# A change to a kernel

A Trainium2 kernel in raw Bass. Each change is traced through the code before it is run; then its result is given, and at the end why.

## The inputs

From the reference program:

~~~python
D_MODEL = 1024
BATCH = 1
SEQ = 512
DEPTH = 2
N_MIXERS = 2
PLE_DIM = 256
CONV_DIM = D_MODEL
CONV_WIDTH = 31
HEAD_DIM = 64
HEADS_PER_GROUP = 8
DILATION_GROUPS = ((128, 1), (512, 4), (2048, 16))
N_GROUPS = len(DILATION_GROUPS)
QKV_DIM = N_GROUPS * HEADS_PER_GROUP * HEAD_DIM
ATTN_OUT_DIM = HEADS_PER_GROUP * HEAD_DIM
BLOCK = 128
ROPE_THETA = 500000.0
ROT_DIM = HEAD_DIM // 4
EPS = 1e-6
NEG_INF = -1e30
N_CONV_LAYERS = (DEPTH + 1) // 2
N_ATTN_LAYERS = DEPTH // 2
OUT_SCALE = (2.0 * DEPTH) ** -0.5
PLE_SCALE = 0.5
DEPTH_2 = 1
CHUNK = 64
ATT_HEADS = 8
ATT_KV_HEADS = 2
ATT_HEAD_DIM = 64
IDX_HEADS = 8
IDX_HEAD_DIM = 64
TOPK_MAX = 256
Q_BLOCK = 128
MLSTM_HEADS = 4
MLSTM_QK_DIM = 64
MLSTM_V_DIM = 128
CONV_WIDTH_2 = 4
MIX_A = ATT_HEADS * ATT_HEAD_DIM
MIX_B = MLSTM_HEADS * MLSTM_V_DIM
D_FF = 2816
D_IN = sum(SPLIT_WIDTHS)
_drawn_inputs = setup_inputs
def setup_inputs(seed=0):
    out = dict(first_inputs(seed))
    for name, value in second_inputs(seed + 1).items():
        if name != "x":
            out[name + "_2"] = value
    return out
def setup_inputs(seed=0):
    import zlib
    import numpy as np
    out = dict(_drawn_inputs(seed))
    spreads = {}
    factors = {'norm_g': 7.191,
     'conv_dw_b': 5.406,
     'conv_ln_g': 8.0,
     'conv_ln_b': 8.0,
     'attn_q_norm': 8.0,
     'attn_k_norm': 8.0,
     'ple_norm_g': 33.731,
     'ffn1_norm_2': 5.276,
     'mix_norm_2': 3.849,
     'q_norm_2': 94.389,
     'k_norm_2': 92.637,
     'idx_k_norm_2': 112.232,
     'conv_b_2': 28.871,
     'b_i_2': 200.0,
     'b_f_2': 39.472,
     'm_head_norm_2': 64.0,
     'ffn2_norm_2': 23.702}
    for name, (base, spread) in spreads.items():
        noise = np.random.default_rng([zlib.crc32(name.encode()), seed]).standard_normal(out[name].shape)
        drawn = base * np.exp(spread * noise) if base else spread * noise
        out[name] = __import__('jax').numpy.asarray(drawn.astype(out[name].dtype))
    for name, factor in factors.items():
        out[name] = (out[name] * factor).astype(out[name].dtype)
    return out
~~~

## The kernel

This version passes the check below. Parts that the changes do not touch are left out, as marked.

~~~python
from collections import defaultdict
from contextlib import ExitStack, contextmanager
import numpy as np
import concourse.bass as bass
from concourse import mybir
P = 128
S = 512
D = 1024
KC = D // P
RING = 4
AHEAD = 3
EPS = 1e-6
NEG = -1e30
TAKEN = -3e38
CONV_W = 31
D_FF = 2816
FF = D_FF // P
HEAD = 64
GROUPS = 3
TOPK = 128
MH = 4
# ... lines 22 to 31 left out
for _name, _n in (("norm_g0", 8), ("norm_g1", 8), ("ple_g0", 8), ("ple_g1", 8), ("taps", 8 * 32), ("ln_g", 8),
                  ("ln_b", 8), ("q_norm", 1), ("k_norm", 1), ("ffn1", 8), ("mix", 8), ("q_norm2", 1),
                  ("k_norm2", 1), ("idx_norm", 1), ("q_pair", 1), ("k_pair", 1), ("turn", 1), ("conv2", 4 * 4), ("conv2_b", 4), ("m_head", 4), ("ffn2", 8),
                  ("b_i", 1), ("b_f", 1), ("inv_freq", 1), ("eps", 1), ("w_mq", 4 * 64), ("w_mk", 4 * 64)):
    PARAMS[_name] = _at
    _at += _n
# ... lines 38 to 44 stand in the diff
TILES = (32, 4, 8, 8, 40, 4, 8, 2 * FF, 24, 28, 16, 4, 8, 2 * FF, 24)
TILES0 = [sum(TILES[:n]) for n in range(15)]
READ0 = [4 + sum(READS[:n]) for n in range(15)]
LAST = 14
# ... lines 49 to 59 left out
class Counts:
    def __init__(self):
        self.n, self.rate, self.i = defaultdict(int), {}, None
    def at(self, sem, off=0):
        v = self.n.get(sem, 0) + off
        if self.i is not None and self.rate.get(sem, 0):
# ... lines 66 to 69 left out
    def up(self, sem, by=1):
        self.n[sem] = self.n.get(sem, 0) + by
        return self.at(sem)
    @contextmanager
    def repeat(self, eng, times, rates):
        before = dict(self.n)
# ... lines 76 to 80 left out
        made = {s: v - before.get(s, 0) for s, v in self.n.items() if v != before.get(s, 0)}
# ... lines 82 to 109 left out
def build(nc, weights, x_in, ple_in, pos_in, params_in, consts_in, masks_in, out, spill):
    ctx = ExitStack()
    with ctx:
        def sb(name, shape, dt=F32):
            return ctx.enter_context(nc.sbuf_tensor(name, shape, dt))
        def sem(name):
            return ctx.enter_context(nc.semaphore(name))
        sb("edge", [P, LINE - LINE // 4])
        X = sb("X", [P, KC, S])
# ... lines 119 to 121 left out
        H_hi, H_lo = scope(("H_hi", [P, KC, S], F32R), ("H_lo", [P, KC, S], F32R))
# ... lines 123 to 126 left out
        w_raw = sb("w_raw", [P, RING, D])
        w_hi = sb("w_hi", [P, RING, D], F32R)
        w_lo = sb("w_lo", [P, RING, D])
        par = sb("par", [P, PARAM_ROW])
        con = sb("con", [P, NCONST])
        sq = sb("sq", [P, 2, S])
        tmp = sb("tmp", [P, 2, S])
        var = sb("var", [P, S])
        r0 = sb("r0", [P, S])
        rs = sb("rs", [P, S])
        rx = sb("rx", [P, S])
        ps = ctx.enter_context(nc.psum_tensor("ps", [P, 8, S], F32))
        def const(name, n=P):
            return con[:, CONSTS[name]:CONSTS[name] + n]
        def col(name, j=0, n=1):
            return par[:, PARAMS[name] + j:PARAMS[name] + j + n]
        ident = const("ident")
        ones = const("ones")
        head_ones = const("head_ones")
        with ExitStack() as s_first:
# ... lines 147 to 149 left out
            with ExitStack() as s_conv:
                cv_Y, cv_G, pl_raw, pl_hi, pl_lo = [s_conv.enter_context(nc.sbuf_tensor(n, [P, m, S], dt)) for n, m, dt in (
                    ("cv_Y", KC, F32), ("cv_G", KC, F32), ("pl_raw", 4, F32), ("pl_hi", 4, F32R), ("pl_lo", 4, F32R))]
                cv_sg, cv_a, cv_yh, cv_yl, cv_acc = scope(
# ... lines 154 to 165 left out
        with ExitStack() as s_mix:
# ... lines 167 to 173 left out
            with ExitStack() as s_ml:
                ml_U, ml_k, ml_m, ml_h, ml_EB, ml_cT = [s_ml.enter_context(nc.sbuf_tensor(n, sh, F32)) for n, sh in (
# ... lines 176 to 182 left out
        landed = [sem(f"landed{i}") for i in range(RING)]
        x_loaded = [sem(f"x_loaded{q}") for q in range(4)]
        par_loaded, late_loaded, con_loaded, ple_loaded, mask_loaded, pos_loaded = (sem(n) for n in (
            "par_loaded", "late_loaded", "con_loaded", "ple_loaded", "mask_loaded", "pos_loaded"))
# ... lines 187 to 189 left out
        lo_landed = [sem(f"lo_landed{i}") for i in range(RING)]
        tile_done = sem("tile_done")
        read_out = sem("read_out")
        ended = {e: sem(f"ended_{e}") for e in ("act", "dve", "pe", "pool")}
# ... lines 194 to 199 stand in the diff
        x_squared = sem("x_squared")
        x_summed = sem("x_summed")
        x_totalled = sem("x_totalled")
        x_new = sem("x_new")
# ... lines 204 to 213 left out
        split_lo = sem("split_lo")
# ... lines 215 to 257 left out
                if v and s not in (tile_done, read_out, "prep", "tile") and s not in landed + lo_landed:
# ... lines 259 to 306 left out
        def attention_over(k, chunk=(), unit=(), step=()):
            for kind, sems in (("chunk", chunk), ("unit", unit), ("step", step)):
                for s in sems:
                    k.n[s] = k.n.get(s, 0) + TIMES[kind]
        def bank_of(tile):
            return tile % 4
        def value_rows(c, g):
            return at_SG[:, c % 2, :] if g == 1 else tmp[:, 1, :]
        def slot_bank(j):
            return 7 * (j % 2)
        def chunk(t, j):
            return t[:, bass.ds(j, 1), :]
        def flat(ap):
# ... lines 320 to 327 stand in the diff
            n_tiles = sum(TILES)
            with sp.Fori(1, n_tiles // RING) as i:
                for u in range(RING):
                    sp.wait_ge(lo_landed[u], 16 * i)
                    sp.dma_start(w_raw[:, u, :], weights[RING * i + u]).then_inc(landed[u], 16)
            for n in range(n_tiles // RING * RING, n_tiles + AHEAD):
                sp.wait_ge(lo_landed[n % RING], 16 * (n // RING))
                sp.dma_start(w_raw[:, n % RING, :], weights[n % N_TILES]).then_inc(landed[n % RING], 16)
            for m in range(KC):
                sp.wait_ge(read_out, READ0[LAST] + m + 1)
                sp.dma_start(out[:, m:m + 1, :], X[:, m:m + 1, :]).then_inc(stored, 16)
            sp.wait_ge(stored, 16 * KC)
        @block.gpsimd
        def _(pool):
            def low(n):
# ... lines 343 to 348 stand in the diff
            pool.wait_ge(dve_out, PAIR_CLEARED)
            for c in range(4):
                for j in range(SLOTS):
                    if j in QK_TILES:
# ... lines 353 to 358 left out
                        for h in range(2):
                            for to, of in ((0, 8), (8, 0)):
                                pool.dma_start(at_pair[h * HEAD + to:h * HEAD + to + 8, n % 2, :],
                                               raw[h * HEAD + of:h * HEAD + of + 8, :]).then_inc(pair_loaded[n % 2], 16)
# ... lines 363 to 366 left out
        def _(act):
            k = Counts()
            k.up(x_summed)
            def link(instr):
                instr.then_inc(act_chain, 1)
# ... lines 372 to 386 stand in the diff
                n = k.n.get(sq_done, 0)
                if n >= 2:
                    act.wait_ge(sq_used, k.at(sq_done, -1))
                act.activation(sq[:, n % 2, :], src, ACT.Square).then_inc(sq_done, 1)
                k.up(sq_done)
            def logs():
                act.preload_act_table_set("natural_log_exp_and_others")
            def guess(bank, scale, made=None, times=1):
                made = x_totalled if made is None else made
                act.wait_ge(made, k.up(made, times))
                if k.n.get(r0_done, 0):
                    act.wait_ge(rs_done, k.at(r0_done))
                link(act.activation(r0[:, :], ps[:, bank, :], ACT.Ln, bias=col("eps"), scale=scale))
                act.activation(r0[:, :], r0[:, :], ACT.Exp, scale=-0.5).then_inc(r0_done, 1)
                k.up(r0_done)
            def guess_var():
                act.wait_ge(var_done, k.up(var_done))
                link(act.activation(r0[:, :], var[:, :], ACT.Ln))
                act.activation(r0[:, :], r0[:, :], ACT.Exp, scale=-0.5).then_inc(r0_done, 1)
                k.up(r0_done)
            def square_x(m, n=1):
                act.wait_ge(x_summed, k.at(x_summed))
                if k.n.get(r0_done, 0):
                    act.wait_ge(rs_done, k.at(r0_done))
                out_t = r0[:, :].rearrange("p (a s) -> p a s", a=1) if n == 1 else sq[:, 0:n, :]
                act.activation(out_t, X[:, m:m + n, :], ACT.Square).then_inc(x_squared, 1)
                k.up(x_squared)
                k.up(x_summed)
            def new_x(m, n, hi, gain, made):
                act.wait_ge(made, k.up(made))
                if hi is not None:
                    for j in range(m, m + n):
                        act.activation(hi[:, j, :], X[:, j, :], ACT.Copy, scale=col(gain, j)).then_inc(split_hi, 1)
                        k.up(split_hi)
                square_x(m, n)
            def split(dst, src_slot=None, src=None):
                act.wait_ge(tmp_done, k.up(tmp_done))
                copy(dst, tmp[:, src_slot, :] if src is None else src).then_inc(split_hi, 1)
# ... lines 425 to 430 left out
            def ple(hi, gain):
# ... lines 432 to 434 left out
                for u in range(KC):
                    k.up(tile_done)
                    act.wait_ge(read_out, k.up(read_out))
                    act.activation(sq[:, u % 2, :], tmp[:, u % 2, :], ACT.Sigmoid).then_inc(gated, 1)
# ... lines 439 to 442 left out
            def adds_to_x(parts, hi, gain, squared=True, between=None, keep=False):
                for u in range(KC):
                    for _ in range(parts):
                        prep()
                    if between is not None:
# ... lines 448 to 450 left out
                    if keep:
                        act.dma_start(spill[:, u:u + 1, :], X[:, u:u + 1, :]).then_inc(x_kept, 16)
            def ffn_up():
                logs()
                guess(4, 1.0 / D)
                with k.repeat(act, FF // 2, {scaled: 2, tmp_done: 2, gated: 2, split_hi: 2, **prep_rates(4)}) as i:
                    for j in range(2):
                        prep()
                        act.wait_ge(scaled, k.up(scaled))
                        act.activation(sq[:, j, :], sq[:, j, :], ACT.Silu).then_inc(gated, 1)
                        k.up(gated)
                        prep()
# ... lines 463 to 489 stand in the diff
            k.up(dve_out)
            def conv_gate(c):
                act.wait_ge(tile_done, CONV_DONE["s", c])
                act.activation(cv_sg[:, c % 2, :], ps[:, 2 * (c % 2) + 1, :], ACT.Sigmoid).then_inc(gated, 1)
                k.up(gated)
            conv_gate(0)
            for c in range(KC):
                prep()
                act.wait_ge(read_out, k.up(read_out))
                copy(cv_yh[:, c % 2, PAD:PAD + S], cv_a[:, c % 2, :]).then_inc(y_hi, 1)
# ... lines 500 to 502 left out
                for n, t in enumerate(DVE_TAPS[c][0:2]):
                    act.activation(cv_acc[:, n, t:S], cv_a[:, c % 2, 0:S - t], ACT.Copy if n else ACT.Identity,
                                   bias=0.0 if n else col("taps", 32 * c + CONV_W),
                                   scale=col("taps", 32 * c + CONV_W - 1 - t)).then_inc(taps_begun, 1)
# ... lines 507 to 511 left out
                act.wait_ge(tile_done, CONV_DONE["g", c])
# ... lines 513 to 520 left out
            def projected(t):
                act.wait_ge(tile_done, k.up(tile_done))
                for q in range(2):
# ... lines 524 to 526 left out
                    copy(dst, src).then_inc(read_out, 1)
# ... lines 528 to 722 left out
            for s_ in range(15):
# ... lines 724 to 745 left out
                if phase == 1 and h < MH:
                    act.wait_ge(diag_done, h + 1)
                    for b in range(NQ):
                        at = key_block(b)
                        last = act.activation(ml_E[:, at.start:at.start + P], ml_NMd[:, b, :], ACT.Exp,
                                              bias=ml_cT[:, b, h:h + 1])
                        if b < NQ - 1:
                            last = act.activation(ml_E[:, at.start + P:at.stop], ml_NM[:, P * (b + 1):S], ACT.Exp,
                                                  bias=ml_cT[:, b, h:h + 1])
# ... lines 755 to 778 left out
            for u in range(32):
# ... lines 780 to 793 left out
                if u - 1 in FILL and FILL[u - 1][0] != "pb":
                    kind, n = FILL[u - 1]
                    act.wait_ge(tile_done, TILES0[10] + FILL_NO[u - 1] + 1)
                    copy(mb[:, n, :] if kind == "gb" else gate_a(n), ps[:, FILL_NO[u - 1] % 2, :]).then_inc(read_out, 1)
# ... lines 798 to 808 left out
            act.dma_start(X[:, 0:4, :], spill[:, 0:4, :]).then_inc(x_back, 16)
# ... lines 810 to 815 left out
            for m in range(4):
                prep()
                act.wait_ge(tmp_done, k.up(tmp_done))
                copy(m_hi[:, 2 * m:2 * m + 2, :], mb[:, 2 * m:2 * m + 2, :]).then_inc(split_hi, 1)
                k.up(split_hi)
                if m == 1:
                    act.dma_start(X[:, 4:8, :], spill[:, 4:8, :]).then_inc(x_back, 16)
# ... lines 823 to 833 left out
        def _(dve):
            k = Counts()
            k.up(x_summed)
            def link(instr):
                instr.then_inc(dve_chain, 1)
                dve.wait_ge(dve_chain, k.up(dve_chain))
            def prep():
                k.up("prep")
# ... lines 842 to 850 stand in the diff
                link(dve.scalar_tensor_tensor(to[:, :], to[:, :], -0.5, var[:, :], ALU.mult, ALU.mult))
                dve.scalar_tensor_tensor(to[:, :], to[:, :], 1.5, r0[:, :], ALU.add, ALU.mult).then_inc(rs_done, 1)
                dve.wait_ge(rs_done, k.up(rs_done))
            def head_var(bank):
                dve.wait_ge(sq_used, k.up(sq_used))
                dve.scalar_tensor_tensor(var[:, :], ps[:, bank, :], 1.0 / HEAD, ex[:, :], ALU.mult, ALU.add)\
# ... lines 857 to 861 left out
            def sum_x(n=1):
                dve.wait_ge(x_squared, k.up(x_squared))
                for j in range(n):
                    src = r0[:, :] if n == 1 else sq[:, j, :]
                    instr = dve.tensor_tensor(var[:, :], var[:, :], src, ALU.add)
# ... lines 867 to 870 left out
            def split_x(m, n, hi, lo, gain):
                if hi is not None:
                    for j in range(m, m + n):
                        dve.wait_ge(split_hi, k.up(split_hi))
                        dve.scalar_tensor_tensor(lo[:, j, :], X[:, j, :], col(gain, j), hi[:, j, :].bitcast(F32),
                                                 ALU.mult, ALU.subtract).then_inc(split_lo, 1)
                        k.up(split_lo)
                sum_x(n)
            def add_x(m, n, src, scale, made):
                dve.scalar_tensor_tensor(X[:, m:m + n, :], src, scale, X[:, m:m + n, :], ALU.mult, ALU.add)\
                    .then_inc(made, 1)
                dve.wait_ge(made, k.up(made))
            def split(dst, src, hi):
                dve.wait_ge(split_hi, k.up(split_hi))
                dve.tensor_tensor(dst, src, hi.bitcast(F32), ALU.subtract).then_inc(split_lo, 1)
                k.up(split_lo)
            def normed(gain, hi=H_hi, lo=H_lo, between=()):
                for c in range(KC + 1):
                    if c < KC:
                        if c >= 2:
                            dve.wait_ge(split_lo, k.at(split_lo))
# ... lines 892 to 907 left out
                    dve.tensor_tensor(tmp[:, v, :], ps[:, bank_of(k.n["prep"] - AHEAD - 1), :], rx[:, :], ALU.mult)\
# ... lines 909 to 916 left out
            def adds_to_x(parts, scale, hi, lo, gain, squared=True, between=None, moved=()):
# ... lines 918 to 926 left out
                for u in range(KC):
                    bank = bank_of(k.n["prep"] - AHEAD) if parts == 1 else u % 4
# ... lines 929 to 933 left out
                    dve.wait_ge(tile_done, k.up(tile_done, parts))
# ... lines 935 to 939 left out
            def ffn_up():
                newton(4, 1.0 / D, rx)
                with k.repeat(dve, FF // 2, {scaled: 2, read_out: 2, tmp_done: 2, gated: 2, split_hi: 2, split_lo: 2,
                                             tile_done: 4, **prep_rates(4)}) as i:
                    for j in range(2):
                        prep()
                        dve.wait_ge(tile_done, k.up(tile_done))
                        dve.tensor_tensor(sq[:, j, :], ps[:, bank_of(k.n["prep"] - AHEAD - 1), :], rx[:, :],
                                          ALU.mult).then_inc(scaled, 1)
                        k.up(scaled)
                        prep()
                        dve.wait_ge(tile_done, k.up(tile_done))
                        dve.tensor_tensor(tmp[:, j, :], ps[:, bank_of(k.n["prep"] - AHEAD - 1), :], rx[:, :],
# ... lines 953 to 955 left out
                        dve.tensor_tensor(tmp[:, j, :], sq[:, j, :], tmp[:, j, :], ALU.mult).then_inc(tmp_done, 1)
                        k.up(tmp_done)
                        split(chunk(mid_lo, 2 * i + j), tmp[:, j:j + 1, :], chunk(mid_hi, 2 * i + j))
# ... lines 959 to 962 left out
            def ple_low(n):
                m = slice(2 * n, 2 * n + 2)
                dve.tensor_tensor(pl_lo[:, m, :], pl_raw[:, m, :], pl_hi[:, m, :].bitcast(F32), ALU.subtract)\
                    .then_inc(dve_out, 1)
# ... lines 967 to 976 stand in the diff
            for c in range(KC):
                dve.wait_ge(gated, k.up(gated))
                a = cv_a[:, c % 2, :]
                dve.tensor_tensor(a, ps[:, 2 * (c % 2), :], cv_sg[:, c % 2, :], ALU.mult).then_inc(read_out, 1)
# ... lines 981 to 986 left out
                for n, t in enumerate(DVE_TAPS[c]):
# ... lines 988 to 990 left out
                    w = col("taps", 32 * c + CONV_W - 1 - t)
# ... lines 992 to 1004 left out
                dve.wait_ge(tile_done, CONV_DONE["d", c])
                dve.tensor_tensor(cv_Y[:, c, :], cv_acc[:, 0, :], ps[:, 5, :], ALU.add).then_inc(y_done, 1)
# ... lines 1007 to 1084 left out
            for c in range(5):
                a = c - 1
                for j in range(SLOTS):
                    if c < 4 and j - 1 in SUM_SLOT:
                        head_var(1)
                    if a >= 0 and 0 <= j <= UNITS:
# ... lines 1091 to 1094 left out
                        if u >= 0:
                            st, probs = at_st[:, u % 4, :], unit_home(a, u)
                            link(dve.tensor_tensor_reduce(
                                out=probs[:, S:S + 2 * P], in0=ps[:, far_bank(a, u), 0:2 * P], in1=at_far[:, :],
                                scale=HEAD ** -0.5, scalar=TAKEN, op0=ALU.add, op1=ALU.max, accum_out=st[:, 3:4]))
# ... lines 1100 to 1205 left out
                link(dve.tensor_tensor(acc[:, b * P:(b + 1) * P], acc[:, b * P:(b + 1) * P], const("diag_block"), ALU.add))
# ... lines 1207 to 1363 left out
            for m in range(4):
# ... lines 1365 to 1370 left out
                dve.tensor_tensor(y, y, g, ALU.add).then_inc(tmp_done, 1)
                dve.wait_ge(tmp_done, k.up(tmp_done))
                split(m_lo[:, 2 * m:2 * m + 2, :], y, m_hi[:, 2 * m:2 * m + 2, :])
                dve.wait_ge(split_lo, k.at(split_lo))
# ... lines 1375 to 1386 left out
        def _(pe):
            k = Counts()
            k.up(x_summed)
            def tile(groups, arriving=None, room=None, between=None):
                s = k.n.get("tile", 0) % RING
                k.up("tile")
                pe.wait_ge(lo_landed[s], k.up(lo_landed[s], 16))
                for bank, first, last, blocks in groups:
                    if room is not None and bank in room:
                        pe.wait_ge(read_out, room[bank])
                    for n, (b, x_hi, x_lo) in enumerate(blocks):
                        if between is not None:
                            between(n)
                        if arriving is not None:
                            pe.wait_ge(split_lo, arriving[n])
                        wh = w_hi[:, s, b * P:(b + 1) * P]
                        wl = w_lo[:, s, b * P:(b + 1) * P].bitcast(F32R)
                        for q, (w, x) in enumerate(((wh, x_hi), (wh, x_lo), (wl, x_hi))):
                            mm = pe.matmul(ps[:, bank, :], w, x, start=first and n == 0 and q == 0,
                                           stop=last and n == len(blocks) - 1 and q == 2,
                                           skip_group_check=between is not None)
                mm.then_inc(tile_done, 1)
            def two_tiles(banks, hi, lo, arriving, order, first_done=None):
                slots = [(k.n["tile"] + n) % RING for n in range(2)]
                k.up("tile", 2)
                ready = [k.up(lo_landed[s], 16) for s in slots]
                for which, b in order:
                    if b == 0:
                        pe.wait_ge(lo_landed[slots[which]], ready[which])
                    pe.wait_ge(split_lo, arriving[b])
                    wh = w_hi[:, slots[which], b * P:(b + 1) * P]
                    wl = w_lo[:, slots[which], b * P:(b + 1) * P].bitcast(F32R)
                    for q, (w, x) in enumerate(((wh, hi), (wh, lo), (wl, hi))):
                        mm = pe.matmul(ps[:, banks[which], :], w, x[:, b, :], start=b == 0 and q == 0,
                                       stop=b == KC - 1 and q == 2, skip_group_check=True)
                    if b == KC - 1:
# ... lines 1423 to 1428 stand in the diff
                first, second = [(0, b) for b in range(KC)], [(1, b) for b in range(KC)]
                return first[:KC - late] + second[:filling] + first[KC - late:] + second[filling:]
            def arrivals(per=1):
                return [k.n[split_lo] - KC // per + 1 + n // per for n in range(KC)]
            def blocks(hi, lo, n=KC, at=0, first=0):
                return [(first + b, hi[:, at + b, :], lo[:, at + b, :]) for b in range(n)]
            def single(hi, lo, arriving=None, least=0, between=None):
                pe.wait_ge(read_out, max(least, k.at(read_out, -3)))
                tile([(bank_of(k.n["tile"]), True, True, blocks(hi, lo))], arriving, between=between)
                k.up(read_out)
            def pair(hi, lo, arriving=None):
                pe.wait_ge(read_out, k.at(read_out, -1))
                for n in range(2):
                    tile([(bank_of(k.n["tile"]), True, True, blocks(hi, lo))], None if n else arriving)
                k.up(read_out)
            def sum_squares(c, n, bank=4, lhsT=None):
                pe.wait_ge(sq_done, k.up(sq_done))
                pe.matmul(ps[:, bank, :], ones if lhsT is None else lhsT, sq[:, (k.n[sq_done] - 1) % 2, :],
                          start=c == 0, stop=c == n - 1).then_inc(sq_used, 1)
                k.up(sq_used)
            def norm(bank=4):
                pe.wait_ge(x_summed, k.at(x_summed))
                pe.matmul(ps[:, bank, :], ones, var[:, :], start=True, stop=True).then_inc(x_totalled, 1)
# ... lines 1452 to 1465 left out
            def down(first, last_pair):
                for m in range(KC):
                    pe.wait_ge(read_out, max(first if m // 2 % 2 == last_pair // 2 else first - 1, k.at(read_out, -3)))
                    for part in range(3):
                        n = min(KC, FF - KC * part)
                        made = [k.n[split_lo] - FF + 1 + KC * part + b for b in range(n)]
                        tile([(m % 4, part == 0, part == 2, blocks(mid_hi, mid_lo, n=n, at=KC * part))],
                             None if m else made)
                    k.up(read_out)
            def up():
                for u in range(2):
                    pe.wait_ge(read_out, k.at(read_out, -1))
                    tile([(bank_of(k.n["tile"]), True, True, blocks(H_hi, H_lo))], None if u else arrivals())
                    if u == 0:
                        norm()
                    tile([(bank_of(k.n["tile"]), True, True, blocks(H_hi, H_lo))])
                    k.up(read_out)
                with k.repeat(pe, FF // 2 - 1, {"tile": 4, read_out: 2, **{lo: 16 for lo in lo_landed}}):
                    for u in range(2):
# ... lines 1485 to 1502 stand in the diff
                    if c:
                        pe.wait_ge(read_out, READ0[0] + c)
                    tile([(a, True, True, blocks(H_hi, H_lo))])
                    tile([(a + 1, True, True, blocks(H_hi, H_lo))])
                if c:
                    pe.wait_ge(gate_out, c)
                tile([(4, True, True, blocks(H_hi, H_lo))])
                if c:
                    pe.wait_ge(y_done, c)
                    pe.matmul(ps[:, 6, :], ones, cv_Y[:, c - 1, :], start=c == 1, stop=False, skip_group_check=True)
# ... lines 1513 to 1528 left out
            pe.matmul(ps[:, 6, :], ones, cv_Y[:, KC - 1, :], start=False, stop=True,
                      skip_group_check=True).then_inc(pe_out, 1)
# ... lines 1531 to 1561 left out
            def step_scores(a, v):
                near, far = (v + 1 if v + 1 < UNITS else None), (v if v >= 0 else None)
                q = 6 * (a % 2)
                if near is not None:
# ... lines 1566 to 1572 left out
                    mm = pe.matmul(ps[:, near_bank(a, near), :], at_raw[rows, q, r:S:4], at_raw[rows, q + 1, :],
                                   start=True, stop=True)
                if far is not None:
# ... lines 1576 to 1583 left out
                    for g in (1, 2):
                        mm = pe.matmul(ps[:, far_bank(a, far), (g - 1) * P:g * P], at_raw[rows, q + 2 * g, r:S:4],
                                       at_raw[rows, q + 2 * g + 1, r:S:4], start=True, stop=True)
                mm.then_inc(s_done, 1)
            def two_values(a, first):
# ... lines 1589 to 1594 left out
                for b in (4, 5, 0, 1, 2, 3):
                    for u in (first, first + 1):
# ... lines 1597 to 1599 left out
                        mm = pe.matmul(ps[rows, 6, r * P + q0:r * P + q1],
                                       at_V[:, 3 * (a % 2) + g, v * P + rows.start:v * P + rows.stop],
                                       at_PT[:, u % 2, BAND_AT[b]:BAND_AT[b] + q1 - q0], start=b == 4, stop=b == 3,
                                       skip_group_check=True)
                        if b == 3:
                            mm.then_inc(o_done, 1)
            def turn_probs(a, u):
# ... lines 1607 to 1610 left out
                for b in range(6):
                    mm = pe.transpose(ps[:, 4 + b // 4, (b % 4) * P:(b % 4 + 1) * P], probs[:, b * P:(b + 1) * P], ident)
# ... lines 1613 to 1699 left out
            def turn_values(h, bank):
# ... lines 1701 to 1703 left out
                for b in range(NQ):
                    mm = pe.transpose(ps[:, bank, b * P:(b + 1) * P], ml_U[:, 4 + h, b * P:(b + 1) * P], ident)
                mm.then_inc(v_turned, 1)
            def index_pairs(b):
                def pair(n):
# ... lines 1709 to 1716 left out
                    for h in (n - 1, n):
                        rows = slice(HEAD * (h % 2), HEAD * (h % 2) + HEAD)
                        pe.matmul(ps[:, 6 + h % 2, 0:P * (b + 1)], ds_U[rows, 4 + h // 2, b * P:(b + 1) * P],
                                  ds_kvi[rows, 1, 0:P * (b + 1)], start=True, stop=True,
                                  skip_group_check=True).then_inc(pe_out, 1)
                        k.up(pe_out)
                return pair
            for t in range(13):
# ... lines 1725 to 1736 left out
                if t == 2:
                    pe.wait_ge(read_out, k.at(read_out, -2))
                    for b in range(NQ):
                        mm = pe.transpose(ps[:, 4, b * P:(b + 1) * P], ml_sm[:, b * P:(b + 1) * P], ident)
                    mm.then_inc(small_turned, 1)
# ... lines 1742 to 1756 left out
                if t == 9:
                    pe.wait_ge(rs_done, k.at(rs_done))
                    pe.wait_ge(gates_done, 1)
                    for b in range(NQ):
                        mm = pe.transpose(ps[:, 4, 4 * b:4 * b + 4], ml_g[:, 0, b * P:(b + 1) * P], ident[0:4, 0:4])
                    mm.then_inc(small_turned, 1)
# ... lines 1763 to 1775 left out
            for s_ in range(15):
# ... lines 1777 to 1786 left out
                if phase == 0 and h < MH:
                    if h == 0:
                        pe.wait_ge(small_copied, 2)
                        pe.wait_ge(v_copied, V0 + 2)
                    else:
# ... lines 1792 to 1798 stand in the diff
                    pe.wait_ge(max_copied, h + 1)
                    pe.wait_ge(qk_copied, MH)
                    for b in range(NQ):
                        mm = pe.matmul(flat(ps[:, 4:7, :])[:, key_block(b)], ml_k[:, h, b * P:(b + 1) * P],
                                       ml_U[0:HEAD, h, b * P:S], start=True, stop=True)
                    mm.then_inc(kq_made, 1)
                if phase == 2 and h < MH:
                    if h:
                        pe.wait_ge(h_done, h)
                    for b in range(NQ):
                        pe.wait_ge(kq_done, NQ * h + b + 1)
                        for bank, w in ((2, ml_U[:, 4 + h, b * P:(b + 1) * P]), (3, ones)):
                            mm = pe.matmul(ps[:, bank, P * b:S], w, ml_E[:, key_block(b)], start=b == 0,
                                           stop=b == NQ - 1, skip_group_check=True)
                    mm.then_inc(sums_made, 1)
                if s_ == 9:
                    pe.wait_ge(var_done, k.at(var_done))
                    pe.wait_ge(read_out, k.at(read_out, -1))
                    for b in range(NQ):
                        mm = pe.transpose(ps[:, 7, b * P:(b + 1) * P], ds_kvi[:, 2, b * P:(b + 1) * P], ident)
                    mm.then_inc(v_turned, 1)
                if s_ in HEAD_SUMS:
                    if s_ > min(HEAD_SUMS):
                        pe.wait_ge(var_done, k.at(var_done))
                    if s_ == 2:
                        pe.wait_ge(v_copied, V0 + MH)
                    if s_ == 10:
                        pe.wait_ge(v_copied, V0 + MH + 1)
# ... lines 1827 to 1834 left out
            def fill(u):
                kind, n = FILL[u]
                if kind == "pb":
                    pe.wait_ge(read_out, k.at(read_out))
                    pe.wait_ge(split_lo, values)
# ... lines 1840 to 1846 left out
            for u in range(33):
                if u < 32:
                    b = SPARSE_UNITS[u][2]
                    pe.wait_ge(p_done, k.up(p_done))
                    for kb in range(b + 1):
                        mm = pe.transpose(ps[:, 6 + u % 2, kb * P:(kb + 1) * P],
# ... lines 1853 to 1859 left out
                if u:
# ... lines 1861 to 1865 left out
                    for kb in range(b + 1):
                        mm = pe.matmul(ps[rows, 2 + b % 2, c * P:(c + 1) * P],
# ... lines 1868 to 1923 left out
def _arrays(x, p, positions, norm_g, conv_w_in, conv_dw, conv_dw_b, conv_ln_g, conv_ln_b, conv_w_out, attn_w_in,
# ... lines 1925 to 1936 left out
        return np.stack([_tiles(a), _tiles(b)], axis=1).reshape(-1, P, a.shape[0])
# ... lines 1938 to 1964 left out
    put(np.stack([t[n] for c in range(4) for n in [s + c for s in (0, 12, 24, 4, 16, 8, 20, 28, 32, 36)]]))
# ... lines 1966 to 1970 left out
        w, np.cumsum([512, 128, 128, 512, 64, 8, 512, 512, 4, 4, 512, D]), axis=1)
# ... lines 1972 to 2013 left out
    inv = (1.0 / (f(500000.0) ** (np.arange(0, 16, 2, dtype=f) / f(16)))).astype(f)
    freq = np.zeros(HEAD, f)
    freq[0:16] = np.tile(inv, 2)
    param("inv_freq", np.tile(freq, 2)[:, None])
    param("eps", np.full((P, 1), EPS, f))
    param("w_mq", w_mq_2[0].transpose(1, 0, 2).reshape(P, -1))
# ... lines 2020 to 2026 stand in the diff
    res = np.arange(4)[None, :, None]
    key = np.arange(S)[None, None, :]
    dist = 4 * lq + res - key
# ... lines 2030 to 2032 left out
    masks = np.where(np.concatenate([near, same, same & ((lq - lk) % 4 == 0)], axis=2), f(0), f(NEG)).astype(f)
# ... lines 2034 to 2040 left out
~~~

## The check

Each version is built for the chip and then run in the instruction-level simulator with its race detector on. The run must end, and the outputs must be finite and agree with the reference within bounds. A version can fail by a data race, a semaphore race, a deadlock, NaN or inf, wrong values, a read of memory that it has not written, or a refusal by the build. The simulator fills memory that was never written with NaN and refuses most reads of bytes that still belong to an earlier tile. The race detector takes semaphore waits and drains, with what follows from them, as order. Queue order serves between TensorE's matmuls and transposes, except in the row-tile case below; on another engine it does not order a compute instruction's write after an earlier compute instruction's read, whatever the distance. It also counts as data races, when nothing orders them, two engines on one PSUM bank and 32-partition quadrant, reads included; two matmuls from different row tiles of one tiling mode into one bank and quadrant; and two Pool instructions in which different Q7 cores both read or both write the same 16 partitions, the cores being counted from each operand's start partition. A wait on an engine's compute instruction covers its earlier compute instructions. Most reads of SBUF or PSUM bytes last written under another tensor's name are refused, padding included.

## Change 1, to the kernel above

~~~diff
--- before.py
+++ after.py
@@ -38,7 +38,7 @@
 NPARAM = _at
 LINE = 128
 PARAM_ROW = -(-NPARAM // LINE) * LINE
-CONSTS = {"ident": 0, "ones": 128, "head_ones": 256, "diag_block": 384, "diag_causal": 512}
+CONSTS = {"ones": 0, "ident": 128, "head_ones": 256, "diag_block": 384, "diag_causal": 512}
 NCONST = 640
 N_TILES = 32 + 4 + 8 + 8 + 40 + 4 + 8 + (2 * FF + 24) + 40 + 8 + 8 + (2 * FF + 24)
 READS = (8, 8, 8, 8, 40, 4, 8, FF, 8, 28, 16, 4, 8, FF, 8)
@@ -194,6 +194,11 @@
         act_chain = sem("act_chain")
         dve_chain = sem("dve_chain")
         gated = sem("gated")
+        first_hi = sem("first_hi")
+        ones_loaded = sem("ones_loaded")
+        first_squared = sem("first_squared")
+        first_summed = sem("first_summed")
+        first_totalled = sem("first_totalled")
         sq_done = sem("sq_done")
         sq_used = sem("sq_used")
         r0_done = sem("r0_done")
@@ -320,8 +325,11 @@
             return ap.rearrange("p a b -> p (a b)")
         @block.sync
         def _(sp):
+            for q in (2, 3):
+                sp.dma_start(X[:, 2 * q:2 * q + 2, :], x_in[:, 2 * q:2 * q + 2, :]).then_inc(x_loaded[q], 16)
             for u in range(RING):
                 sp.dma_start(w_raw[:, u, :], weights[u]).then_inc(landed[u], 16)
+            sp.wait_ge(lo_landed[1], 16)
             for q in range(2):
                 sp.dma_start(pl_raw[:, 2 * q:2 * q + 2, :], ple_in[q]).then_inc(ple_loaded, 16)
             sp.dma_start(par[:, PARAMS["w_mq"]:NPARAM], params_in[:, PARAMS["w_mq"]:NPARAM]).then_inc(late_loaded, 16)
@@ -343,6 +351,8 @@
                 u = n % RING
                 pool.wait_ge(hi_done, n + 1)
                 pool.dma_start(w_lo[:, u, :], w_raw[:, u, :], accum_op=ALU.add).then_inc(lo_landed[u], 16)
+            pool.dma_start(ones, consts_in[:, CONSTS["ones"]:CONSTS["ones"] + P]).then_inc(ones_loaded, 16)
+            pool.dma_start(con[:, P:NCONST], consts_in[:, P:NCONST]).then_inc(con_loaded, 16)
             first = TILES0[4] + AHEAD + 1
             for n in range(first):
                 low(n)
@@ -372,15 +382,20 @@
                 act.wait_ge(act_chain, k.up(act_chain))
             def copy(out_ap, in_ap):
                 return act.activation(out_ap, in_ap, ACT.Copy)
-            def prep():
+            def prep_hi():
                 n = k.n.get("prep", 0)
                 s = n % RING
                 act.wait_ge(landed[s], k.up(landed[s], 16))
                 if n >= RING:
                     act.wait_ge(tile_done, k.at("prep", 1 - RING))
-                copy(w_hi[:, s, :], w_raw[:, s, :])
+                return copy(w_hi[:, s, :], w_raw[:, s, :])
+            def prep_low():
+                s = k.n.get("prep", 0) % RING
                 act.activation(w_lo[:, s, :].bitcast(F32R), w_raw[:, s, :], ACT.Copy, scale=-1.0).then_inc(hi_done, 1)
                 k.up("prep")
+            def prep():
+                prep_hi()
+                prep_low()
             def prep_rates(tiles, **more):
                 return {"prep": tiles, **{landed[s]: 4 * tiles for s in range(RING)}}
             def square(src):
@@ -463,27 +478,28 @@
                         act.wait_ge(tmp_done, k.up(tmp_done))
                         copy(chunk(mid_hi, 2 * i + j), tmp[:, j:j + 1, :]).then_inc(split_hi, 1)
                         k.up(split_hi)
+            for q in (0, 1):
+                act.dma_start(X[:, 2 * q:2 * q + 2, :], x_in[:, 2 * q:2 * q + 2, :]).then_inc(x_loaded[q], 16)
             act.dma_start(par[:, 0:PARAMS["w_mq"]], params_in[:, 0:PARAMS["w_mq"]]).then_inc(par_loaded, 16)
-            act.dma_start(con[:, :], consts_in).then_inc(con_loaded, 16)
-            for q in range(4):
-                act.dma_start(X[:, 2 * q:2 * q + 2, :], x_in[:, 2 * q:2 * q + 2, :]).then_inc(x_loaded[q], 16)
             begin(k, 0)
-            prep()
-            for q in range(4):
-                act.wait_ge(x_loaded[q], 16)
-                if q >= 2:
-                    act.wait_ge(sq_used, q - 1)
-                act.activation((sq, tmp)[q % 2][:, :, :], X[:, 2 * q:2 * q + 2, :], ACT.Square).then_inc(sq_done, 1)
-                k.up(sq_done)
-                if q == 1:
-                    prep()
             logs()
+            act.wait_ge(x_loaded[2], 16)
+            act.activation(sq[:, :, :], X[:, 4:6, :], ACT.Square).then_inc(first_squared, 1)
+            act.wait_ge(x_loaded[3], 16)
+            for j in range(2):
+                act.activation(tmp[:, j, :], X[:, 6 + j, :], ACT.Square).then_inc(first_squared, 1)
+            prep_hi().then_inc(first_hi, 1)
             act.wait_ge(par_loaded, 16)
-            guess(7, 1.0 / D, sq_used, 4)
+            guess(7, 1.0 / D, first_totalled)
+            prep_low()
+            prep_hi().then_inc(first_hi, 1)
+            prep_low()
             for c in range(KC):
                 split(H_hi[:, c, :], c % 2)
-            prep()
-            prep()
+                if c in (1, 4):
+                    prep_hi()
+                if c in (2, 5):
+                    prep_low()
             act.wait_ge(ple_loaded, 32)
             copy(pl_hi[:, :, :], pl_raw[:, :, :]).then_inc(act_out, 1)
             k.up(act_out)
@@ -842,9 +858,10 @@
             def prep_rates(tiles):
                 return {"prep": tiles}
             def newton(bank, scale, to, made=None, times=1):
-                k.up(x_totalled if made is None else made, times)
+                made = x_totalled if made is None else made
+                dve.wait_ge(made, k.up(made, times))
+                link(dve.tensor_scalar(var[:, :], ps[:, bank, :], scale, EPS, ALU.mult, ALU.add))
                 dve.wait_ge(r0_done, k.up(r0_done))
-                link(dve.tensor_scalar(var[:, :], ps[:, bank, :], scale, EPS, ALU.mult, ALU.add))
                 refine(to)
             def refine(to):
                 link(dve.tensor_tensor(to[:, :], r0[:, :], r0[:, :], ALU.mult))
@@ -967,10 +984,15 @@
                 k.up(dve_out)
             for y in (cv_yh, cv_yl):
                 dve.memset(y[:, :, 0:PAD].bitcast(F32), 0.0)
+            for q, t in ((0, cv_a), (1, cv_acc)):
+                dve.wait_ge(x_loaded[q], 16)
+                x = X[:, 2 * q:2 * q + 2, :]
+                link(dve.tensor_tensor(t[:, :, :], x, x, ALU.mult))
+                dve.tensor_tensor(t[:, 0, :], t[:, 0, :], t[:, 1, :], ALU.add).then_inc(first_summed, 1)
             prep()
             prep()
             dve.wait_ge(par_loaded, 16)
-            newton(7, 1.0 / D, rx, sq_used, 4)
+            newton(7, 1.0 / D, rx, first_totalled)
             normed("norm_g0")
             prep()
             prep()
@@ -1423,6 +1445,27 @@
                         mm.then_inc(tile_done, 1)
                         if which == 0 and first_done is not None:
                             first_done()
+            def first_tiles(arriving, late):
+                k.up("tile", 2)
+                for s in range(2):
+                    k.up(lo_landed[s], 16)
+                for n in range(KC + late):
+                    for s in range(2):
+                        if n < KC:
+                            if n == 0:
+                                pe.wait_ge(first_hi, s + 1)
+                            pe.wait_ge(split_lo, arriving[n])
+                            for x in (H_hi, H_lo):
+                                pe.matmul(ps[:, s, :], w_hi[:, s, n * P:(n + 1) * P], x[:, n, :],
+                                          start=n == 0 and x is H_hi, stop=False, skip_group_check=True)
+                        if n >= late:
+                            if n == late:
+                                pe.wait_ge(lo_landed[s], 16)
+                            b = n - late
+                            mm = pe.matmul(ps[:, s, :], w_lo[:, s, b * P:(b + 1) * P].bitcast(F32R), H_hi[:, b, :],
+                                           start=False, stop=b == KC - 1, skip_group_check=True)
+                            if b == KC - 1:
+                                mm.then_inc(tile_done, 1)
             def by_turns():
                 return [(which, b) for b in range(KC) for which in range(2)]
             def held_back(late, filling):
@@ -1485,18 +1528,24 @@
                         pair(H_hi, H_lo)
                 k.up(split_lo, FF)
             begin(k, 0)
+            pe.wait_ge(ones_loaded, 16)
+            pe.wait_ge(first_squared, 1)
+            for j in range(2):
+                pe.matmul(ps[:, 7, :], ones, sq[:, j, :], start=j == 0, stop=False)
+            pe.wait_ge(first_summed, 1)
+            pe.matmul(ps[:, 7, :], ones, cv_a[:, 0, :], start=False, stop=False)
+            for j in range(2):
+                pe.wait_ge(first_squared, 2 + j)
+                pe.matmul(ps[:, 7, :], ones, tmp[:, j, :], start=False, stop=False)
+            pe.wait_ge(first_summed, 2)
+            pe.matmul(ps[:, 7, :], ones, cv_acc[:, 0, :], start=False, stop=True).then_inc(first_totalled, 1)
             pe.wait_ge(con_loaded, 16)
-            for q in range(4):
-                pe.wait_ge(sq_done, k.up(sq_done))
-                for j in range(2):
-                    mm = pe.matmul(ps[:, 7, :], ones, (sq, tmp)[q % 2][:, j, :], start=q + j == 0, stop=q + j == 4)
-                mm.then_inc(sq_used, 1)
-                k.up(sq_used)
+            k.up(first_totalled)
             k.up(r0_done)
             k.up(rs_done)
             k.up(split_lo, KC)
             k.up(act_out)
-            two_tiles((0, 1), H_hi, H_lo, arrivals(), by_turns())
+            first_tiles(arrivals(), 3)
             for c in range(KC):
                 if c + 1 < KC:
                     a = 2 * ((c + 1) % 2)
@@ -1792,7 +1841,7 @@
                         pe.wait_ge(kq_done, NQ * h)
                     for n in range(2):
                         mm = pe.matmul(ps[:, 5 - n, :],
-                                       con[32 * n:32 * n + MH, 32 * n + h:32 * n + h + 1].to_broadcast([MH, P]),
+                                       ident[32 * n:32 * n + MH, 32 * n + h:32 * n + h + 1].to_broadcast([MH, P]),
                                        ml_m[32 * n:32 * n + MH, :], start=True, stop=True)
                     mm.then_inc(max_made, 1)
                 if phase == 1 and h < MH:
@@ -2020,7 +2069,7 @@
     param("w_mk", w_mk_2[0].transpose(1, 0, 2).reshape(P, -1))
     r, c = np.arange(P)[:, None], np.arange(P)[None, :]
     consts = np.concatenate(
-        [np.eye(P, dtype=f), np.ones((P, P), f), (r // HEAD == c // HEAD).astype(f),
+        [np.ones((P, P), f), np.eye(P, dtype=f), (r // HEAD == c // HEAD).astype(f),
          np.where((r < 64) & (c >= 64), f(NEG), f(0)), np.where(c < r, f(NEG), f(0))],
         axis=1).astype(f)
     lq = np.arange(P)[:, None, None]
~~~

### Trace

1. The hunks in order.
- CONSTS and the `consts` array swap "ident" and "ones" (columns 0 and 128).
- New semaphores: `first_hi`, `ones_loaded`, `first_squared`, `first_summed`, `first_totalled`.
- SP loads X quarters 2 and 3 first, and holds pl_raw behind `lo_landed[1]`.
- Pool loads `ones`, then the rest of `con`.
- ACT's `prep` splits into `prep_hi` and `prep_low`.
- ACT start: loads X quarters 0 and 1, squares X[4:8] into sq and tmp, and interleaves the preps differently.
- DVE `newton`: the wait on `made` becomes real, and the read of `ps[:, bank, :]` moves ahead of the wait on `r0_done`.
- DVE start: squares and sums X[0:4] in cv_a and cv_acc.
- PE: new `first_tiles` on banks 0 and 1, a new square sum in bank 7, and `con[...]` becomes `ident[...]` in the max matmul.

2. Constants. CONSTS puts "ones" at 0 and "ident" at 128; the array begins `np.ones((P, P), f), np.eye(P, dtype=f)`. These agree. The max matmul once took columns 32n+h of `con`, where the identity stood at 0; it now indexes `ident`, and thus selects the same values. Pool's two DMAs cover columns 0..127 and 128..639, which together make NCONST = 640. PE waits `ones_loaded` 16 before its first matmul, then `con_loaded` 16.

3. Loads of X. Semaphores `x_loaded[2]` and `[3]` are raised by SP; `[0]` and `[1]` by ACT; each gets one DMA of 16. ACT waits for 2 and 3 before squaring, DVE waits for 0 and 1. DVE later reads all of X in `normed`. Does it know that quarters 2 and 3 have landed? It waits `first_totalled` 1, which PE raises after `first_squared` 3, which ACT raises after `x_loaded[3]`. That chain covers it.

4. Square sum. ACT raises `first_squared` to 1 (both sq slots), then 2 and 3 (tmp 0, tmp 1). PE waits 1, then 2, then 3. DVE raises `first_summed` to 1 (cv_a) and 2 (cv_acc); PE waits 1 and 2 before reading slot 0 of each. The product is chained through `link` before the add reads it. PE issues 2 + 1 + 2 + 1 = 6 matmuls into bank 7, the first with start=True and the last with stop=True. Slot 0 of each DVE buffer holds the sum of two squares, so all eight chunks are counted once. The value is right.

5. Weight preps. ACT's order is hi(0), low(0), hi(1), low(1), then hi(2) after c=1, low(2) after c=2, hi(3) after c=4, low(3) after c=5. `prep` advances only in `prep_low`, so each hi and low share a slot. `first_hi` becomes 1 and 2 for slots 0 and 1, and PE waits `first_hi` s+1. Pool's low(n) waits `hi_done` n+1, raised by the low activation. SP's wait on `lo_landed[1]` 16 needs low(1), which depends on ACT's second prep, and that on `first_totalled`, `par_loaded` and weights. None of these depends on pl_raw, so no cycle appears. The w_mq parameters come later still, and nothing in this opening needs them.

6. `first_tiles`, with late=3, runs n from 0 to 10. At n=0 slots 0 and 1 each take hi·H_hi (start=True) and hi·H_lo. At n=3 it waits `lo_landed[s]` 16 and begins the low part with b=0. At n=7 it takes hi block 7 and low block 4. At n=10 it takes low block 7 with stop=True, and raises `tile_done`. Each bank gets 24 matmuls, the same products as before. H_hi[b] was covered by `split_lo` arriving[b]. The two banks are separate zero regions, so neither start clears the other's bits.

7. Counters. The old `sq_done` and `sq_used` increments at the start are gone on ACT, PE and DVE together: `guess` and `newton` no longer count `sq_used` by 4. ACT's later `square` therefore starts at n=0 and skips its wait for the first two; sq's opening reader finished before `first_totalled`, which ACT awaited. That reuse is ordered.

8. `newton` on DVE. The new lines are `dve.wait_ge(made, k.up(made, times))`, then `tensor_scalar(var[:, :], ps[:, bank, :], scale, EPS, ...)`, and only afterwards `dve.wait_ge(r0_done, ...)`. The question is who else touches that bank at this time. ACT's `guess` runs `act.wait_ge(made, k.up(made, times))`, then `act.activation(r0[:, :], ps[:, bank, :], ACT.Ln, ...)`.

9. The first trip with numbers. PE raises `first_totalled` to 1 on its last bank 7 matmul. ACT waits `par_loaded` 16 and `first_totalled` 1, then reads ps bank 7, all 128 partitions. DVE waits `par_loaded` 16 and `first_totalled` 1, then reads ps bank 7, all 128 partitions. Does anything order the two reads? ACT's `r0_done` is raised after its Ln and Exp, but DVE waits on it after its own read. ACT has no wait on DVE's `tensor_scalar` before the Ln: `r0_done` has count 0 there, so the `rs_done` wait is skipped. The `dve_chain` increment from `link` is awaited by DVE only. Nothing orders them.

10. Whether reads alone matter: the Trainium skill, in "PSUM — Partial Sum Buffer", says that two engines on one bank and quadrant at once collide, ScalarE read with VectorE read included, and that colliding readers mostly get wrong data. The check also counts reads on one bank and quadrant. In the old order DVE's read came after `r0_done`, and therefore after ACT's Ln.

11. The same pair recurs in `ffn_up`, with `guess(4, 1.0 / D)` against `newton(4, 1.0 / D, rx)`, both released by `x_totalled`. As for `var`, PE's norm matmul reads it before raising `x_totalled`, so the moved write to var is safe. The bank is the only casualty.

12. Weighing. The opening sum, the tile order and the counters close in the printed lines; `begin` and the scope layout of cv_a and cv_acc are left out and not judged. The unordered ACT and DVE reads of PSUM bank 7 exist on every schedule, and come near the very start, before any output value. The forecast is a data race as a PSUM bank conflict.

Verdict before the run: it fails with a data race (chance of passing: 3 in 100).

### Result

The version failed with a data race.

~~~text
PsumBankConflict: PSUM bank conflict (core 0): Activation READ(ps) and the earlier DVE READ(ps) both use PSUM bank 7, partitions 0-31, and nothing orders them: the earlier instruction is DVE instruction #7 and engine Activation is only synchronized with DVE instructions through #6.
Prior Instruction I-3324 : DVE TensorScalarPtr wait:S[first_totalled]>=1 out=[dt.float32@var_set:[[512, 128], [1, 512]]] in=[dt.float32@ps_set+3584:[[4096, 128], [1, 512]], 0.0009765625, 0.000001] op0=AluOpType.mult reverse0=False op1=AluOpType.add reverse1=False apply_transpose=False is_tensor_scalar_addr=False is_scalar_tensor_tensor=False is_tensor_tensor_scan=False negate_second_output=False  update:S[dve_chain]++1
Current Instruction I-880 : ACT Activation wait:S[first_totalled]>=1 out=[dt.float32@r0_set:[[512, 128], [1, 512]]] in=[dt.float32@ps_set+3584:[[4096, 128], [1, 512]], dt.float32@par_set+363:[[896, 128], [1, 1]], 0.0009765625, 0] func=ActivationFunctionType.Ln  update:S[act_chain]++1
~~~

## Trying a fix

Steps 8 to 10 found this fault. DVE #7, TensorScalarPtr, is `newton`'s read and I-880 is `guess`'s Ln; each waits only `first_totalled` 1. ACT knows DVE through #6 alone. The repair must put DVE's bank read after `r0_done`, in the shared `newton`, which also mends step 11's bank 4.

~~~diff
--- before.py
+++ after.py
@@ -861,6 +861,6 @@
                 made = x_totalled if made is None else made
                 dve.wait_ge(made, k.up(made, times))
+                dve.wait_ge(r0_done, k.up(r0_done))
                 link(dve.tensor_scalar(var[:, :], ps[:, bank, :], scale, EPS, ALU.mult, ALU.add))
-                dve.wait_ge(r0_done, k.up(r0_done))
                 refine(to)
             def refine(to):
~~~

`r0_done` is raised by the Exp, which follows the chained Ln, so every bank read in `newton` comes after ACT's read. No new cycle forms: Ln and Exp wait for nothing that this DVE read supplies. The counts stay as they were, with the real wait on `made` kept. The risk is a hidden second fault in the new opening, such as an overlap of `cv_a` or `cv_acc` in the left-out scope layout. The printed order otherwise closes, which favours a pass. Chance of passing: 83 in 100.

The patched version passed the check.

The pass confirms that `newton`'s bank read after `r0_done` clears the race; the patched version was not run on a chip. It is a cure with more order than needed: "must put DVE's bank read after `r0_done`" is too strong, since completion of the Ln is enough. The patch puts the two lines back in their old order, and so takes back this one part of the change: the `tensor_scalar` can no longer overlap the Exp. A wait for the Ln's completion alone would allow that overlap. The redundant wait on `made` was not tested alone.

## Why change 1 failed

The rule, in the check and in the Trainium skill's "PSUM — Partial Sum Buffer", is that two engines on one bank and quadrant need an order, reads included. Before the change, the wait on `r0_done` stood ahead of the `tensor_scalar`, so the Ln had finished.

A chip is exposed too: the page measures ScalarE read against VectorE read raising `PSUM_COLLISION`. Whether these two overlap on a given execution was not run.

The trace in hindsight. Steps 8 to 10 decided it, and they hold. Step 11's recurrence in `ffn_up` follows from the same two helpers, and the failing run stopped before it could show it; the patched version does not have it, since both calls go through the repaired `newton`. Its pass also shows no fault for the checker in the constants swap, square sum, `first_tiles` and counters. `begin` and the layout of `cv_a` and `cv_acc` rested on left-out lines, as step 12 said, and the pass shows no fault there.

To carry over. When a PSUM access is moved ahead of a wait, check that something still orders it against every other engine's accesses to that bank and quadrant, even if both only read.
